# A change to a kernel

A Trainium2 kernel in raw Bass. Each change is traced through the code before it is run; then its result is given, and at the end why.

## The inputs

From the reference program:

~~~python
D_MODEL = 1024
BATCH = 1
SEQ = 256
DEPTH = 2
N_A = DEPTH // 2
N_B = DEPTH - N_A
N_DENSE = (DEPTH + 1) // 2
N_MOE = DEPTH // 2
GLA_HEADS = 4
GLA_DK = D_MODEL // 2 // GLA_HEADS
GLA_DV = D_MODEL // GLA_HEADS
GLA_QK = GLA_HEADS * GLA_DK
GLA_V = GLA_HEADS * GLA_DV
GLA_GATE_RANK = 16
GLA_GATE_NORM = 16.0
GLA_CHUNK = 64
GLA_IN = 2 * GLA_QK + GLA_V + GLA_GATE_RANK + GLA_V
SB_HEADS = 8
SB_HEAD_DIM = D_MODEL // SB_HEADS
SB_BLOCK = 128
FFN_DIM = 2816
N_EXPERTS = 8
TOP_K = 2
EXPERT_DIM = 3584
RMS_EPS = 1e-6
HEAD_DIM = 64
A_HEADS = 16
A_WIDTH = A_HEADS * HEAD_DIM
DILATED_PAIRS = ((128, 1), (512, 4), (2048, 16))
B_HEADS = D_MODEL // (2 * HEAD_DIM)
B_QK_WIDTH = 2 * B_HEADS * HEAD_DIM
B_V_DIM = 2 * HEAD_DIM
B_WIDTH = B_HEADS * B_V_DIM
IN_WIDTHS = (A_WIDTH, A_WIDTH, A_WIDTH, A_WIDTH,
             B_QK_WIDTH, B_QK_WIDTH, B_WIDTH, B_WIDTH,
             D_MODEL, D_MODEL)
IN_TOTAL = sum(IN_WIDTHS)
ROPE_THETA = 500000.0
ROPE_DIM = HEAD_DIM // 4
def setup_inputs(seed=0):
    out = dict(first_inputs(seed))
    for name, value in second_inputs(seed + 1).items():
        if name != "x":
            out[name + "_2"] = value
    return out
def setup_inputs(seed=0):
    import zlib
    import numpy as np
    out = dict(_drawn_inputs(seed))
    spreads = {}
    factors = {'norm_w_2': 3.996, 'lambda_k1_2': 3.127, 'subln_w_2': 8.0}
    for name, (base, spread) in spreads.items():
        noise = np.random.default_rng([zlib.crc32(name.encode()), seed]).standard_normal(out[name].shape)
        drawn = base * np.exp(spread * noise) if base else spread * noise
        out[name] = jnp.asarray(drawn.astype(out[name].dtype))
    for name, factor in factors.items():
        out[name] = (out[name] * factor).astype(out[name].dtype)
    return out
~~~

## The kernel

This version passes the check below. Parts that the changes do not touch are left out, as marked.

~~~python
import math
from contextlib import ExitStack, nullcontext
import concourse.bass as bass
from concourse import mybir
F32 = mybir.dt.float32
F32R = mybir.dt.float32r
I32 = mybir.dt.int32
ALU = mybir.AluOpType
ACT = mybir.ActivationFunctionType
AX = mybir.AxisListType.X
P = 128
D = 1024
S = 256
TT = S // P
KC = D // P
# ... lines 16 to 18 left out
GLA_QK, GLA_V = GLA_H * GLA_DK, GLA_H * GLA_DV
# ... lines 20 to 29 left out
A_H, A_HD = 16, 64
B_H, B_HD = 8, 64
NEG = -1e30
SLOT = 4 * 512
SPLIT = 3
LINE = 512
FIRST, SECOND = slice(0, SLOT // 2), slice(SLOT // 2, SLOT)
RING, RING_WIDE = 2, 4
MOE_RING = 7
G_ATTN0, G_FFN0, G_KV, G_ATTN1, G_FFN1, G_HY0, G_HY1 = (KC * i for i in range(7))
G_BGATE = 7 * KC
G_HEAD = G_BGATE + GLA_H
# ... lines 42 to 51 left out
def room(ctx, nc, name, shape, dt=F32):
# ... lines 53 to 59 left out
        self.sem = ctx.enter_context(nc.semaphore(name))
        self.base = 0
    def at(self, n):
        return self.base + n
    def close(self, n):
        self.base += n
class Sems:
    def __init__(self, K, names):
        self.of = {}
# ... lines 69 to 75 left out
    def at(self, name, n):
        return self.of[name].at(n)
    def close(self, **counts):
        for name, n in counts.items():
            self.of[name].close(n)
class Stream:
    def __init__(self, nc, ctx, prefix, high, low):
        self.nc, self.ctx, self.prefix, self.high, self.low = nc, ctx, prefix, high, low
        self.rounded = ctx.enter_context(nc.semaphore(prefix + "rounded"))
# ... lines 85 to 87 left out
        self.used = ctx.enter_context(nc.semaphore(prefix + "used"))
        self.landing = {}
        self.landed = {}
        self.last = {}
        self.tiles = []
        self.parts = {}
        self.issued = 0
        self.cursor = {"act": 0, "dve": 0}
        self.taken = 0
        self.slot = 0
        self.first_half = None
    def sem(self, slot):
        if slot not in self.landing:
            self.landing[slot] = self.ctx.enter_context(self.nc.semaphore(f"{self.prefix}landed_{slot}"))
            self.landed[slot] = 0
        return self.landing[slot]
# ... lines 104 to 108 left out
        parts = parts_of(memory)
        self.parts[n] = (parts, self.last[name] + 1 if name in self.last else 0)
        self.last[name] = n
# ... lines 112 to 117 left out
        (dst, src), = self.parts.pop(0)[0]
# ... lines 119 to 131 left out
    def round_tile(self, act, place, memory, landed, value, before, first_half=None):
# ... lines 133 to 159 left out
    def operand(self, place, cols):
        return self.high[:, place, cols], self.low[:, place, cols]
# ... lines 162 to 167 left out
def build(nc, I, out, stop=None, cap=CAP):
    with ExitStack() as ctx:
        K = Core()
        K.nc, K.I, K.ctx, K.cap = nc, I, ctx, cap
        K.block = ctx.enter_context(nc.Block())
        def sb(name, shape, dt=F32):
            return room(ctx, nc, name, shape, dt)
        K.h = sb("h", [P, TT, D])
        K.xT = (sb("xT_high", [P, KC, S], F32R), sb("xT_low", [P, KC, S], F32R))
        K.xn = sb("xn", [P, TT, D])
        K.ring = sb("ring", [P, RING, SLOT])
        high, low = sb("w_high", [P, SPLIT, SLOT], F32R), sb("w_low", [P, SPLIT, SLOT], F32R)
        K.consts = sb("consts_sb", [P, N_CONST])
        K.gains = sb("gains_sb", [P, N_GAINS])
        K.stat, K.sums, K.sums2 = sb("stat", [P, 4, TT]), sb("sums", [P, 2, TT]), sb("sums_again", [P, 2, TT])
        K.rstd, K.rstd1 = sb("rstd", [P, TT]), sb("rstd_first", [P, TT])
        K.bank = [ctx.enter_context(nc.psum_tensor(f"bank{i}", [P, 512], F32)) for i in range(8)]
        K.W = Stream(nc, ctx, "w_", high, low)
        K.s_x00, K.s_x01, K.s_half, K.s_x1, K.s_ident, K.s_consts, K.s_out = (ctx.enter_context(nc.semaphore(n)) for n in ("x_loaded_00", "x_loaded_01", "first_half_landed", "x_loaded_1", "ident_loaded", "consts_loaded", "out_stored"))
        K.mm, K.evac_act, K.evac_dve = (Sem(nc, ctx, n) for n in ("matmul", "evac_act", "evac_dve"))
        K.norm = {n: Sem(nc, ctx, n) for n in ("sumsq", "var", "std", "rstd", "xT_psum", "xT_high", "xT_low", "rowed", "sumsq2", "chain_norm", "std2",
                                               "h_scaled", "scaled_first", "scaled")}
        K.norm["chain"] = K.norm["chain_norm"]
        K.wr = tuple(sb("route_w_" + n, [P, KC, N_EXPERTS], F32R) for n in ("high", "low"))
        K.s_wr_high, K.s_wr_low = (ctx.enter_context(nc.semaphore("route_w_" + n)) for n in ("rounded", "rest"))
        K.gains_twice = sb("gains_twice", [P, KC])
        K.s_twice = ctx.enter_context(nc.semaphore("gains_twice"))
        K.w_router = sb("w_router", [P, KC, N_EXPERTS])
        K.s_router = ctx.enter_context(nc.semaphore("moe_router_loaded"))
        K.s_rows = ctx.enter_context(nc.semaphore("rows_loaded"))
        K.row_of_norm, K.row_last = sb("row_of_norm", [P, D]), sb("row_last", [P, D])
        K.lam_in = sb("lam_in", [P, 2, 4, B_HD])
        K.sems = {}
# ... lines 201 to 205 left out
        K.hy = K.sems
        K.const = lambda name: K.consts[:, C_AT[name][0]:C_AT[name][0] + C_AT[name][1]]
        K.ident = K.const("ident")
        K.slots = [(i, K.ring[:, i, :]) for i in range(RING)]
        before_hybrid = ctx.enter_context(ExitStack())
        wide = room(before_hybrid, nc, "ring_wide", [P, RING_WIDE - RING, SLOT], F32)
        K.slots_wide = K.slots + [(RING + i, wide[:, i, :]) for i in range(RING_WIDE - RING)]
        plan_weights(K)
        load_inputs(K)
        turn = gla(K, start_turn(K))
        with ExitStack() as shared:
# ... lines 217 to 219 left out
            turn = stick_breaking(K, turn)
        turn = moe(K, turn)
        before_hybrid.close()
        turn = hybrid(K, 0, turn)
# ... lines 224 to 228 left out
        def _(act):
            act.dma_start(K.ident, K.I["consts"][:, 0:P]).then_inc(K.s_ident, 16)
            act.dma_start(K.gains[:], K.I["gains"]).then_inc(K.s_ident, 16)
# ... lines 232 to 247 left out
def start_turn(K):
    turn = Turn(K, [(K.gains[:, G_ATTN0:G_ATTN0 + KC], K.xT)], ((4, 5), (6, 7)), lambda n, t: (K.s_x1 if n else (K.s_x00, K.s_x01)[t], 16))
    with nullcontext(K.block) as block:
        @block.tensor
        def _(pe):
            pe.wait_ge(K.s_ident, 32)
            turn.pe(pe, 0)
# ... lines 255 to 262 left out
        def _(dve):
            dve.wait_ge(K.s_ident, 32)
            K.nc.vector.tensor_tensor(K.gains_twice[:], K.gains[:, G_LAST:G_LAST + KC], K.gains[:, G_HY0:G_HY0 + KC], ALU.mult).then_inc(K.s_twice, 1)
            turn.dve(dve, 0)
            K.W.prepare(dve, "dve", 1)
    return turn
def store(K, out):
    with nullcontext(K.block) as block:
        @block.sync
        def _(sync):
            dst = out.rearrange("b (t p) d -> p (b t) d", p=P)
            for n, t in ((0, 0), (0, 1), (1, 0), (1, 1)):
                cols = slice(512 * n, 512 * (n + 1))
                sync.wait_ge(K.norm["scaled" if t else "scaled_first"].sem, n + 1)
                sync.dma_start(dst[:, t, cols], K.h[:, t, cols]).then_inc(K.s_out, 16)
            sync.wait_ge(K.s_out, 64)
def tile_parts(src):
    return lambda dst: [(dst, src)]
def plan_proj(K, name, n, slots, head=False, given=0):
    at = list(range(K.W.taken, K.W.taken + given))
    at += [K.W.plan(slots, tile_parts(K.I[name][2 * j + half])) for j, half in tile_order(n, head)[given:]]
    return at[::2]
def step_order(n):
    order = [("guA", 0), ("guB", 0)]
# ... lines 287 to 300 stand in the diff
def wait_projected_before(K, eng, beside):
    eng.wait_ge(K.evac_act.sem, beside.act_before)
    eng.wait_ge(K.evac_dve.sem, beside.dve_before)
class Turn:
    def __init__(self, K, targets, banks, ready):
        self.K, self.targets, self.banks, self.ready, self.nt = K, targets, banks, ready, len(targets)
        self.base = {}
        for name, n in (("sumsq", 4), ("var", 1), ("std", 1), ("rstd", 1), ("xT_psum", 4), ("xT_high", 4 * self.nt), ("xT_low", 4 * self.nt)):
            sem = K.norm[name]
            self.base[name] = sem.base
            sem.close(n)
    def wait(self, eng, name, n):
        eng.wait_ge(self.K.norm[name].sem, self.base[name] + n)
    def part(self, n, j, t):
        return 2 * self.nt * n + 2 * j + t + 1
    def operand(self, eng, n, t, j=0):
        self.wait(eng, "xT_low", self.part(n, j, t))
    def scaled(self, eng):
        self.wait(eng, "rstd", 1)
    def pe(self, pe, n):
        K = self.K
# ... lines 322 to 329 left out
    def act(self, act, n):
        K = self.K
        for j, (_, dst) in enumerate(self.targets):
            for t in range(TT):
# ... lines 334 to 337 left out
                for c in range(4):
                    last = K.nc.scalar.activation(self.piece(dst[0], n, t, c), K.bank[self.banks[n][t]][:, c * P:(c + 1) * P], ACT.Copy,
                                                  scale=self.gain(j, n, c))
                last.then_inc(K.norm["xT_high"].sem, 1)
    def dve(self, dve, n):
        K = self.K
        for j, (_, dst) in enumerate(self.targets):
# ... lines 345 to 351 left out
    def squares(self, act, n):
        K = self.K
# ... lines 354 to 357 left out
    def act_rest(self, act):
        self.root(act)
    def dve_rest(self, dve):
        self.inverse(dve)
    def late(self, dve):
        pass
    def total(self, dve):
        self.wait(dve, "sumsq", 4)
        self.K.nc.vector.scalar_tensor_tensor(out=self.K.stat[:, 0, :], in0=self.K.sums[:, 0, :], scalar=EPS * D, in1=self.K.sums[:, 1, :],
                                              op0=ALU.add, op1=ALU.add).then_inc(self.K.norm["var"].sem, 1)
# ... lines 368 to 372 left out
        self.K.nc.vector.reciprocal(self.K.rstd[:], self.K.stat[:, 1, :]).then_inc(self.K.norm["rstd"].sem, 1)
# ... lines 374 to 381 left out
        K = self.K
# ... lines 383 to 386 left out
    def total(self, dve):
        self.times_row(dve, 1, (0,))
        Turn.total(self, dve)
    def scale_first(self, act):
        K = self.K
# ... lines 392 to 396 left out
        K = self.K
        self.wait(dve, "rowed", 2)
        K.nc.vector.tensor_scalar(K.h[:, 1, 0:512], K.h[:, 1, 0:512], K.rstd[:, 1:2], None, ALU.mult).then_inc(K.norm["scaled"].sem, 1)
        K.nc.vector.scalar_tensor_tensor(out=K.h[:, 1, 512:D], in0=K.h[:, 1, 512:D], scalar=K.rstd[:, 1:2], in1=self.row[:, 512:D],
                                         op0=ALU.mult, op1=ALU.mult).then_inc(K.norm["scaled"].sem, 1)
# ... lines 402 to 410 left out
        K = self.K
# ... lines 412 to 417 left out
        K = self.K
# ... lines 419 to 423 left out
        K, n = self.K, 0
# ... lines 425 to 440 left out
        K = self.K
# ... lines 442 to 444 left out
        K.nc.vector.tensor_tensor(K.rstd[:], K.stat[:, 3, :], K.rstd1[:], ALU.mult).then_inc(K.norm["rstd"].sem, 1)
    def act_rest(self, act):
        self.root(act)
        self.squares_again(act, 0)
        self.squares_again(act, 1)
        self.root_again(act)
    def dve_rest(self, dve):
        self.times_row(dve, 0)
        self.times_row(dve, 1)
        self.inverse(dve)
        self.inverse_again(dve)
# ... lines 456 to 458 left out
        K = self.K
# ... lines 460 to 463 left out
def tile_order(n, head):
    first = [(0, 0), (1, 0), (0, 1), (1, 1)] if head else [(0, 0), (0, 1), (1, 0), (1, 1)]
    return first + [(j, half) for j in range(2, n) for half in range(2)]
def project(K, blocks, lhs, dst=None, head=None, tail=None, lhs_ready=(), target=lambda j: 0):
    nc, W = K.nc, K.W
    n, first = len(blocks), W.taken
    assert blocks[0] == first
    W.taken += 2 * n
    lhs = lhs if isinstance(lhs, list) else [lhs] * n
    add = dst is None
    if add:
        assert n == 2
        dst = lambda j, t: K.h[:, t, 512 * j:512 * (j + 1)]
    order = tile_order(n, head)
    with nullcontext(K.block) as block:
        @block.sync
        def _(sync):
            W.issue(sync)
# ... lines 482 to 548 left out
def added(K):
    base = (K.evac_act.base, K.evac_dve.base)
    return lambda n, t: ((K.evac_dve if t else K.evac_act).sem, base[t] + n + 1)
# ... lines 552 to 556 left out
        last = matmul3(nc, bank[:], tuple(x[:, kk, t * P:(t + 1) * P] for x in lhs), W.operand(place, slice(k * 512, (k + 1) * 512)),
                       start=(kk == 0), stop=(kk == KC - 1))
    return last
def transposes(nc, K, bank, srcs, width=P):
    for j, src in enumerate(srcs):
        last = nc.tensor.transpose(bank[:, j * width:(j + 1) * width], src, K.ident)
    return last
def gla(K, head):
    nc, W, B = K.nc, K.W, K.bank
    first, first_out = K.t_gla[0], K.t_gla_out[0]
    order = tile_order(6, True)
    assert first == W.taken == 0 and first_out == 12
    W.taken += 16
    with ExitStack() as ctx:
        def sb(name, shape):
            return room(ctx, nc, name, shape, F32)
        def sem(name):
            return K.ctx.enter_context(nc.semaphore(name))
        U = sb("gla_u", [P, TT, 2 * GLA_QK + 2 * GLA_V])
# ... lines 576 to 598 left out
        flat = lambda x: x[:].rearrange("p h s -> p (h s)")
# ... lines 600 to 603 left out
        ev = Sems(K, ("w_lr_high", "w_lr_low", "diag", "rows_psum", "rows", "lr", "lrT", "sigmoid", "z", "ln", "b", "exp", "end", "endexp", "qk_turned", "qd", "turned", "pT", "score", "masked", "values_out", "state", "silu",
                      "values", "squared", "head_var", "head_std", "yb", "ogT", "oT_high", "merged", "chain_b", "chain", "out"))
# ... lines 606 to 616 left out
        def projected(eng, j):
            eng.wait_ge(K.evac_act.sem, in_act + j + 1)
            eng.wait_ge(K.evac_dve.sem, in_dve + j + 1)
        with nullcontext(K.block) as block:
# ... lines 621 to 763 left out
            def _(act):
# ... lines 765 to 770 left out
                def tiles(upto):
                    W.prepare(act, "act", upto)
                def block_out(j):
                    act.wait_ge(K.mm.sem, K.mm.at(j + 1))
                    nc.scalar.activation(U[:, 0, 512 * j:512 * (j + 1)], B[(2 * j) % 4][:], ACT.Copy, scale=K.rstd[:, 0:1]).then_inc(K.evac_act.sem, 1)
# ... lines 776 to 778 left out
                def squares(g, t):
                    act.wait_ge(ev["values"], ev.at("values", out_index(g, t)))
                    for hd in heads(g):
                        nc.scalar.activation(K.xn[:, t, hd * GLA_DV:(hd + 1) * GLA_DV], pair(B[O_BANK[g, t]])[:, hd % 2, :], ACT.Square,
                                             accum_out=stat_at(0, g, t, hd % 2)).then_inc(ev["squared"], 1)
# ... lines 784 to 786 left out
                def silu(g):
# ... lines 788 to 790 left out
                def y_high(g, t):
                    act.wait_ge(ev["ogT"], ev.at("ogT", out_index(g, t)))
                    act.wait_ge(W.used, 11 + g)
                    for c in range(2):
                        ins = nc.scalar.activation(K.xT[0][:, 4 * g + c:4 * g + 4:2, t * P:(t + 1) * P], quad(B[YT_BANK[g, t]])[:, c:4:2, :], ACT.Copy,
                                                   scale=K.gains[:, G_HEAD + c:G_HEAD + c + 1])
# ... lines 797 to 810 left out
                nc.scalar.activation(rows[:], B[5][0:GLA_RANK, 0:S], ACT.Copy).then_inc(ev["rows"], 1)
# ... lines 812 to 814 left out
                then(nc.scalar.activation(flat(ab), flat(ab), ACT.Exp, scale=-1.0))
                nc.scalar.activation(flat(ab), flat(ab), ACT.Ln, bias=1.0).then_inc(ev["ln"], 1)
                tiles(8)
                block_out(2)
                tiles(9)
                act.wait_ge(ev["b"], ev.at("b", 1))
                nc.scalar.activation(flat(eb), flat(ab), ACT.Exp, scale=1.0 / GATE_NORM).then_inc(ev["exp"], 1)
# ... lines 822 to 830 stand in the diff
                squares(0, 0)
                block_out(4)
                squares(0, 1)
                tiles(13)
                root(0)
                silu(0)
                squares(1, 0)
# ... lines 838 to 851 left out
            def _(dve):
# ... lines 853 to 858 left out
                def tiles(upto):
                    W.prepare(dve, "dve", upto)
                def block_out(j):
                    dve.wait_ge(W.used, order.index((j, 1)) + 1)
                    nc.vector.tensor_scalar(U[:, 1, 512 * j:512 * (j + 1)], B[(2 * j + 1) % 4][:], K.rstd[:, 1:2], None, ALU.mult).then_inc(K.evac_dve.sem, 1)
# ... lines 864 to 934 left out
                nc.vector.tensor_tensor_scan(flat(ab), reset[:], flat(za), 0.0, ALU.mult, ALU.add).then_inc(ev["b"], 1)
                dve.wait_ge(ev["b"], ev.at("b", 1))
                ch = lambda x: flat(x).rearrange("p (n c) -> p n c", c=GLA_C)
                nc.vector.tensor_tensor(ch(za), ch(ab)[:, :, GLA_C - 1:GLA_C].broadcast_to([P, GLA_H * N_CHUNK, GLA_C]), ch(ab),
                                        ALU.subtract).then_inc(ev["end"], 1)
                block_out(2)
                tiles(9)
                for g in range(2):
                    dve.wait_ge(ev["qk_turned"], ev.at("qk_turned", 2 * g + 1))
                    dve.wait_ge(ev["exp"], ev.at("exp", 1))
                    nc.vector.scalar_tensor_tensor(out=two(qd, g), in0=B[4 + 2 * g][:], scalar=GLA_DK ** -0.5, in1=two(eb, g),
                                                   op0=ALU.mult, op1=ALU.mult).then_inc(ev["qd"], 1)
                for g in range(2):
                    dve.wait_ge(ev["qk_turned"], ev.at("qk_turned", 2 * g + 2))
                    dve.wait_ge(ev["exp"], ev.at("exp", 2))
                    nc.vector.tensor_tensor(two(ki, g), B[5 + 2 * g][:], two(enb, g), ALU.mult).then_inc(ev["qd"], 1)
# ... lines 951 to 959 stand in the diff
                tiles(11)
                next_state(1, 0)
                next_state(1, 1)
                next_state(0, 2)
                tiles(12)
                block_out(4)
# ... lines 966 to 980 left out
                add(0, 1)
                tail.dve(dve, 0)
                add(1, 0)
                add(1, 1)
# ... lines 985 to 991 stand in the diff
    nc, W, B = K.nc, K.W, K.bank
    N, first = FFN_STEPS, W.taken
    W.taken += 3 * N
    number = K.t_ffn
    with ExitStack() as ctx:
# ... lines 997 to 1001 left out
        tail = Turn(K, [(K.gains[:, G_KV:G_KV + KC], K.xT), (K.gains[:, G_ATTN1:G_ATTN1 + KC], K.xq)], ((4, 5), (6, 7)),
                    lambda n, t: (f["added"], first_added + 2 * n + t + 1))
        with nullcontext(K.block) as block:
            @block.sync
            def _(sync):
                W.issue(sync)
            @block.tensor
            def _(pe):
# ... lines 1010 to 1021 left out
                def turn(c):
                    pe.wait_ge(f["hid"], f.at("hid", 2 * c + 2))
                    if c >= 2:
                        pe.wait_ge(f["hT"], f.at("hT", c - 1))
                    transposes(nc, K, B[6 + c % 2], [hid[:, c % 2, t, part * P:(part + 1) * P] for part in range(2) for t in range(TT)]).then_inc(f["tp"], 1)
# ... lines 1027 to 1089 left out
            def _(dve):
                def low_turned(c):
                    dve.wait_ge(f["high"], f.at("high", c + 1))
                    flat = [x[:, c % 2, :, :].rearrange("p f s -> p (f s)") for x in hT]
# ... lines 1094 to 1104 left out
                for c in range(N):
# ... lines 1106 to 1111 left out
                    for t in range(TT):
                        dve.wait_ge(f["silu"], f.at("silu", 2 * c + t + 1))
# ... lines 1114 to 1118 left out
                    if 0 < c < N - 1:
                        W.prepare(dve, "dve", number["dn", c - 1] + 1 + SPLIT)
                low_turned(N - 1)
                add(0, 0)
                add(0, 1)
                W.prepare(dve, "dve", number["dn", N - 2] + 1 + SPLIT)
                add(1, 0)
                tail.dve(dve, 0)
# ... lines 1127 to 1182 stand in the diff
                        transposes(nc, K, B[b], [U[:, t, at + hd * P:at + (hd + 1) * P] for hd in (2 * i, 2 * i + 1) for t in range(TT)]).then_inc(e["turned"], 1)
# ... lines 1184 to 1293 stand in the diff
    return K.I["hy0_tiles"][2 * j + half]
def pair_tile(K, pair, u):
    return K.I["moe_tiles"][bass.ds(pair, 1), u].rearrange("e p n -> (e p) n")
class ExpertSems:
    def __init__(self, nc, ctx, prefix, stream, first, value, start):
        (self.sel, self.gath, self.xh, self.xg, self.silu, self.hid, self.tp, self.hh, self.hT, self.ya, self.yv, self.gps,
         self.gst, self.sc, self.add, self.half) = (
            ctx.enter_context(nc.semaphore(prefix + n)) for n in
# ... lines 1302 to 1307 left out
def moe(K, head):
    nc, W, B = K.nc, K.W, K.bank
    E, N, PAIRS = N_EXPERTS, MOE_STEPS, N_PAIRS
    STEPS = 2 * N
    order = step_order(STEPS)
# ... lines 1313 to 1315 left out
    with ExitStack() as ctx:
        def sb(name, shape, dt=F32):
            return room(ctx, nc, "moe_" + name, shape, dt)
# ... lines 1319 to 1322 left out
        for u in order:
            W.plan(slots, tile_parts(pair_tile(K, 0, number[u])))
        run0 = W.tiles[first:]
        per_slot = {}
        for kind, c in order:
            name = run0[number[kind, c]][1]
            per_slot[name] = per_slot.get(name, 0) + 16
        with nullcontext(K.block) as block:
            @block.sync
            def _(sync):
                sync.wait_ge(W.used, K.t_sb_out[0] + 1)
                W.issue(sync, W.cursor["dve"])
        posm = sb("slot_of", [P, TT, E + 2])
        gate = sb("gate", [P, TT, E + 2])
        table = sb("table", [1, E + 1], I32)
        sel = sb("sel", [P, TT, 2 * P], F32R)
        selT = sb("selT", [P, S], F32R)
        slot_gate = sb("slot_gate", [P, 1])
        rows = (sb("rows_high", [P, TT, D], F32R), sb("rows_low", [P, TT, D], F32R))
        xg = (sb("x_high", [P, KC, 2 * P], F32R), sb("x_low", [P, KC, 2 * P], F32R))
# ... lines 1343 to 1354 left out
        def gather(pe, G, n, turned):
            pe.wait_ge(G.sel, n + 1)
            pe.wait_ge(K.s_xn, TT)
            for g, b in enumerate(GATHERED):
                if g == 3 and turned is not None:
                    pe.wait_ge(G.hT, turned)
                for k in (2 * g, 2 * g + 1):
                    parts = [(i, t) for t in range(TT) for i in range(2)]
# ... lines 1363 to 1413 left out
            def turn(s):
                pe.wait_ge(G.hid, n * STEPS + s + 1)
                transposes(nc, K, turn_bank(s), [hid[:, s % 2, f * P:(f + 1) * P] for f in range(2)]).then_inc(G.tp, 1)
# ... lines 1417 to 1676 left out
        def sb(name, shape):
            return room(ctx, nc, "route_" + name, shape, F32)
# ... lines 1679 to 1691 left out
            def _(sync):
                K.W.issue(sync, K.W.cursor["dve"])
# ... lines 1694 to 1776 left out
BEFORE_A, BESIDE_A, BESIDE_B = (QA, KA, VA), (QB, KB, ZA, ZB, VB), (GA, GB)
# ... lines 1778 to 1818 left out
    def close(self):
        for sem in (self.K.mm, self.K.evac_act, self.K.evac_dve):
            sem.close(self.n)
# ... lines 1822 to 1843 left out
            def _(sync):
                W.issue(sync, W.cursor["dve"])
            @block.tensor
            def _(pe):
                head.pe(pe, 0)
            @block.scalar
            def _(act):
                act.wait_ge(K.s_twice, 1)
                head.act(act, 0)
                head.squares(act, 0)
            @block.vector
            def _(dve):
                dve.wait_ge(K.s_rows, 176)
                dve.wait_ge(K.s_twice, 1)
                head.dve(dve, 0)
    with ExitStack() as ctx:
        attention = ctx.enter_context(ExitStack())
        def sb(name, shape, dt=F32, ctx=attention):
            return room(ctx, nc, f"hy{layer}_{name}", shape, dt)
# ... lines 1863 to 1886 left out
        def close(**counts):
            for name, n in counts.items():
                E[name].close(n)
# ... lines 1890 to 1892 left out
        def take_q(act, dst, g, n, bank):
            wait(act, "qk_turned", 2 * n + 1)
            nc.scalar.activation(dst(2, 2 * g), B[bank][:], ACT.Copy).then_inc(E["q_out"].sem, 1)
        def take_k(dve, dst, g, n, bank):
            wait(dve, "qk_turned", 2 * n + 2)
            nc.vector.tensor_copy(dst(2, 2 * g), B[bank][:]).then_inc(E["k_out"].sem, 1)
# ... lines 1899 to 1913 left out
            def _(sync):
                W.issue(sync)
# ... lines 1916 to 1924 left out
                def turn(h):
                    wait(pe, "weights", h + 1)
                    if h:
                        wait(pe, "pT", h)
                    transposes(nc, K, B[1], [pc[:, h % 2, i * P:(i + 1) * P] for i in range(3)]).then_inc(E["turned"].sem, 1)
# ... lines 1930 to 2107 left out
            def _(sync):
                W.issue(sync)
            @block.tensor
            def _(pe):
                def score(h):
                    for m in range(2):
                        if h:
                            wait(pe, "masked", 4 * (h - 1) + 2 * m + 2)
                        scores(B[m], b_q, b_k, h, 64 * m).then_inc(E["score"].sem, 1)
                def turn(h):
                    wait(pe, "weights", h + 1)
                    if h:
                        wait(pe, "pT", h)
                    transposes(nc, K, B[2], [pc[:, h % 2, i * P:(i + 1) * P] for i in range(3)]).then_inc(E["turned"].sem, 1)
# ... lines 2122 to 2256 left out
            def _(sync):
                W.issue(sync)
            @block.tensor
            def _(pe):
                def turn(src, j, bank):
                    t, hf = j // 2, j % 2
                    transposes(nc, K, B[bank], [src[:, t, (4 * hf + c) * P:(4 * hf + c + 1) * P] for c in range(4)]).then_inc(E["turned"].sem, 1)
# ... lines 2264 to 2491 left out
~~~

## The check

Each version is built for the chip and then run in the instruction-level simulator with its race detector on. The run must end, and the outputs must be finite and agree with the reference within bounds. A version can fail by a data race, a semaphore race, a deadlock, NaN or inf, wrong values, a read of memory that it has not written, or a refusal by the build. The simulator fills memory that was never written with NaN and refuses most reads of bytes that still belong to an earlier tile.

## Change 1, to the kernel above

~~~diff
--- before.py
+++ after.py
@@ -287,14 +287,14 @@
     for c in range(1, n):
         order += [("guA", c), ("guB", c), ("dn", c - 1)]
     return order + [("dn", n - 1)]
+SB_BLOCKS = ((0, 0), (1, D), (3, 512), (4, D + 512), (2, 2 * D), (5, 2 * D + 512))
 def plan_weights(K):
     I, wide = K.I, K.slots_wide
     K.t_gla = plan_proj(K, "gla_in_tiles", 6, wide, True)
     K.t_gla_out = plan_proj(K, "gla_out_tiles", 2, wide, True)
     K.t_ffn = {u: K.W.plan(wide, tile_parts(I["ffn_tiles"][i])) for i, u in enumerate(step_order(FFN_STEPS))}
-    sb_in = plan_proj(K, "sb_in_tiles", 6, wide, True)
-    K.t_sb = [sb_in[:3], sb_in[3:]]
-    K.t_sb_out = plan_proj(K, "sb_out_tiles", 2, wide)
+    K.t_sb = [K.W.plan(wide, tile_parts(I["sb_in_tiles"][2 * SB_BLOCKS[j][0] + half])) for j, half in tile_order(6, True)]
+    K.t_sb_out = plan_proj(K, "sb_out_tiles", 2, wide, True)
 def wait_all(eng, waits):
     for sem, n in waits:
         eng.wait_ge(sem, n)
@@ -822,9 +822,9 @@
                 nc.scalar.activation(flat(enb), flat(ab), ACT.Exp, scale=-1.0 / GATE_NORM).then_inc(ev["exp"], 1)
                 act.wait_ge(ev["end"], ev.at("end", 1))
                 nc.scalar.activation(flat(za), flat(za), ACT.Exp, scale=1.0 / GATE_NORM).then_inc(ev["endexp"], 1)
-                tiles(10)
                 block_out(3)
                 ke_out(0)
+                tiles(10)
                 tiles(11)
                 ke_out(1)
                 tiles(12)
@@ -951,9 +951,9 @@
                 dve.wait_ge(ev["endexp"], ev.at("endexp", 1))
                 for g in range(2):
                     nc.vector.tensor_tensor(two(ke, g), B[5 + 2 * g][:], two(za, g), ALU.mult).then_inc(ev["qd"], 1)
-                tiles(10)
                 masked(0)
                 block_out(3)
+                tiles(10)
                 masked(1)
                 next_state(0, 0)
                 next_state(0, 1)
@@ -985,7 +985,7 @@
         K.mm.close(6)
         K.evac_act.close(8)
         K.evac_dve.close(8)
-        ev.close(exp=2, z=1, ln=1, silu=2, values=4, oT_high=4, head_var=2, head_std=2, squared=8, score=2, qk_turned=4, yb=8,
+        ev.close(exp=2, z=1, ln=1, silu=2, values=4, oT_high=4, head_var=2, head_std=2, squared=8, score=2, qk_turned=4, yb=8, out=3,
                  chain=4, chain_b=2, turned=2, pT=2, masked=2, values_out=6, sigmoid=1, merged=4)
     return tail
 def ffn(K, head):
@@ -1127,56 +1127,65 @@
                 add(1, 1)
     f.close(gu=N, silu=2 * N, hid=2 * N, tp=N, high=N, hT=N, down=3, added=4)
     return tail
-def staged(n, stages):
-    for i in range(n + max(lag for lag, _ in stages)):
-        for lag, f in stages:
-            if 0 <= i - lag < n:
-                f(i - lag)
 def stick_breaking(K, head):
     nc, B, W = K.nc, K.bank, K.W
     W3 = 3 * P
+    first, first_out = K.t_sb[0], K.t_sb_out[0]
+    order, out_order = tile_order(6, True), tile_order(2, True)
+    assert first == W.taken and first_out == first + 12
+    W.taken += 16
     with ExitStack() as ctx:
         def sb(name, shape):
             return room(ctx, nc, name, shape, F32)
-        def sem(name):
-            return K.ctx.enter_context(nc.semaphore("sb_" + name))
         U, xq = K.sb_u, K.xq
-        lhs = [K.xT, xq, K.xT]
-        project(K, K.t_sb[0], lhs, lambda j, t: U[:, t, D * j:D * j + 512], head=head, target=lambda j: j % 2)
+        oT = xq
+        lhs = [K.xT, xq, K.xT, xq, K.xT, K.xT]
+        dst = lambda j, t: U[:, t, SB_BLOCKS[j][1]:SB_BLOCKS[j][1] + 512]
         kT, qT = sb("sb_kT", [P, SB_H, S]), sb("sb_qT", [P, SB_H, S])
         la = sb("sb_la", [P, 2, 2, W3])
-        keep = sb("sb_keep", [P, 2, 2, W3])
+        drop = sb("sb_drop", [P, 2, 2, W3])
         mw = sb("sb_mw", [P, 2, 2, W3])
         beta = sb("sb_beta", [P, 2, 2, W3])
         e = Sems(K, ("turned", "q_out", "k_out", "score", "abs", "expn", "ln", "zp", "keep", "mkeep", "beta", "stay", "logw", "exp", "weights", "values",
-                     "oT_high", "oT"))
+                     "oT_high", "oT", "out"))
         SC = SB_HD ** -0.5
-        beside = Beside(K, K.t_sb[1], lambda j, t: U[:, t, D * j + 512:D * (j + 1)], (B[6], B[7]), lhs)
-        order = [("turn", 0), ("score", 0), ("tile", 0), ("turn", 1), ("tile", 1), ("score", 1), ("stay", 0), ("tile", 2), ("stay", 1),
-                 ("tile", 3), ("values", 0), ("turn", 2), ("score", 2), ("tile", 4), ("values", 1), ("turn", 3), ("score", 3),
-                 ("tile", 5), ("stay", 2), ("stay", 3), ("values", 2), ("values", 3)]
-        oT = xq
-        assert order.index(("values", 0)) > order.index(("tile", 3))
+        in_act, in_dve = K.evac_act.base, K.evac_dve.base
+        tail = Turn(K, [(K.gains[:, G_FFN1:G_FFN1 + KC], K.xT)], ((4, 5), (6, 7)),
+                    lambda n, t: ((K.evac_dve.sem, in_dve + 6 + n + 1) if t else (K.evac_act.sem, in_act + 6 + n + 1)))
+        VALUES_BANK = (4, 5, 6, 7)
+        STAY_BANK = (4, 6, 6, 4)
         flat = lambda x, i: x[:, i % 2, :, :].rearrange("p h w -> p (h w)")
         mask2 = K.const("sbmask").unsqueeze(1).broadcast_to([P, 2, W3])
-        def walk(**parts):
-            for what, i in order:
-                parts[what](i)
+        def projected(eng, j):
+            eng.wait_ge(K.evac_act.sem, in_act + j + 1)
+            eng.wait_ge(K.evac_dve.sem, in_dve + j + 1)
         with nullcontext(K.block) as block:
             @block.sync
             def _(sync):
                 W.issue(sync)
             @block.tensor
             def _(pe):
+                def tile_in(v, t):
+                    j, half = order[v]
+                    if j >= 2 and half == 0:
+                        evac, base = ((K.evac_act, in_act), (K.evac_dve, in_dve))[t]
+                        pe.wait_ge(evac.sem, base + j - 1)
+                    if j < 2:
+                        if half == 0 and (j, t) != (0, 0):
+                            pe.wait_ge(*head.ready(1, j))
+                        head.operand(pe, half, t, j)
+                    last = block_half(nc, B[(2 * j + t) % 4], lhs[j], W, (first + v) % SPLIT, t, half, pe, first + v + 1)
+                    if t == 1:
+                        last.then_inc(W.used, 1)
+                    elif half == 1:
+                        last.then_inc(K.mm.sem, 1)
                 def turn(i):
-                    if i == 0:
-                        wait_projected_before(K, pe, beside)
+                    if i % 2 == 0:
+                        projected(pe, i)
+                        projected(pe, i + 1)
                     if i == 2:
-                        pe.wait_ge(K.evac_act.sem, K.evac_act.at(2))
-                        pe.wait_ge(K.evac_dve.sem, K.evac_dve.at(2))
-                    if i >= 2:
-                        pe.wait_ge(e["oT"], e.at("oT", i - 1))
-                    if i:
+                        pe.wait_ge(e["logw"], e.at("logw", 2))
+                    if i % 2:
                         pe.wait_ge(e["q_out"], e.at("q_out", i))
                         pe.wait_ge(e["k_out"], e.at("k_out", i))
                     for b, at in ((5, D), (4, 0)):
@@ -1184,110 +1193,274 @@
                 def score(i):
                     pe.wait_ge(e["q_out"], e.at("q_out", i + 1))
                     pe.wait_ge(e["k_out"], e.at("k_out", i + 1))
-                    if i:
-                        pe.wait_ge(e["beta"], e.at("beta", 2 * i))
+                    if i == 2:
+                        pe.wait_ge(e["logw"], e.at("logw", 4))
+                    if i % 2:
+                        pe.wait_ge(e["zp"], e.at("zp", 2 * i))
                     for g in range(2):
-                        z, h = B[g], 2 * i + g
+                        z, h = B[6 + g], 2 * i + g
                         nc.tensor.matmul(z[:, 0:S], kT[:, h, 0:P], qT[:, h, :], start=True, stop=True)
                         nc.tensor.matmul(z[:, S:W3], kT[:, h, P:S], qT[:, h, P:S], start=True, stop=True).then_inc(e["score"], 1)
                 def stay(i):
                     pe.wait_ge(e["mkeep"], e.at("mkeep", i + 1))
-                    if i:
-                        pe.wait_ge(e["logw"], e.at("logw", 2 * i))
+                    if i == 0:
+                        pe.wait_ge(e["k_out"], e.at("k_out", 2))
+                        pe.wait_ge(e["q_out"], e.at("q_out", 2))
+                    if i == 1 or i == 2:
+                        pe.wait_ge(e["zp"], e.at("zp", 4 * i))
+                    if i == 3:
+                        pe.wait_ge(e["oT"], e.at("oT", 2))
                     for g in range(2):
-                        b, m = B[2 + g], mw[:, i % 2, g, :]
+                        b, m = B[STAY_BANK[i] + g], mw[:, i % 2, g, :]
                         nc.tensor.matmul(b[:, 0:S], K.const("later"), m[:, 0:S], start=True, stop=True, skip_group_check=True)
                         nc.tensor.matmul(b[:, P:S], K.const("ones"), m[:, S:W3], start=False, stop=True, skip_group_check=True)
                         nc.tensor.matmul(b[:, S:W3], K.const("later"), m[:, S:W3], start=True, stop=True, skip_group_check=True).then_inc(e["stay"], 1)
                 def values(i):
                     pe.wait_ge(e["weights"], e.at("weights", i + 1))
-                    pe.wait_ge(e["k_out"], e.at("k_out", min(i + 2, 4)))
-                    if i:
-                        pe.wait_ge(e["oT"], e.at("oT", i))
-                    if i == 2:
-                        pe.wait_ge(K.evac_act.sem, K.evac_act.at(3))
-                        pe.wait_ge(K.evac_dve.sem, K.evac_dve.at(3))
+                    projected(pe, 4 + i // 2)
+                    if i < 2:
+                        pe.wait_ge(e["k_out"], e.at("k_out", 4))
+                        pe.wait_ge(e["q_out"], e.at("q_out", 4))
                     for g in range(2):
-                        h, b, x = 2 * i + g, B[4][:, g * S:(g + 1) * S], mw[:, i % 2, g, :]
+                        h, b, x = 2 * i + g, B[VALUES_BANK[i]][:, g * S:(g + 1) * S], mw[:, i % 2, g, :]
                         v = U[:, :, 2 * D + h * P:2 * D + (h + 1) * P]
                         nc.tensor.matmul(b, v[:, 0, :], x[:, 0:S], start=True, stop=True, skip_group_check=True)
                         last = nc.tensor.matmul(b[:, P:S], v[:, 1, :], x[:, S:W3], start=False, stop=True, skip_group_check=True)
                     last.then_inc(e["values"], 1)
-                walk(turn=turn, score=score, stay=stay, values=values, tile=lambda v: beside.pe(pe, v))
+                def tile_out(j, half, t):
+                    tile = first_out + out_order.index((j, half))
+                    pe.wait_ge(e["oT"], e.at("oT", 2 * half + 2))
+                    if half == 0:
+                        projected(pe, 4 + j)
+                    return block_half(nc, B[2 * j + t], oT, W, tile % SPLIT, t, half, pe, tile + 1)
+                for v in range(4):
+                    tile_in(v, 0)
+                    tile_in(v, 1)
+                    if v == 0:
+                        head.pe(pe, 1)
+                tile_in(4, 0)
+                turn(0)
+                tile_in(4, 1)
+                score(0)
+                tile_in(5, 0)
+                turn(1)
+                tile_in(5, 1)
+                score(1)
+                tile_in(6, 0)
+                tile_in(6, 1)
+                tile_in(7, 0)
+                stay(0)
+                tile_in(7, 1)
+                stay(1)
+                tile_in(8, 0)
+                turn(2)
+                tile_in(8, 1)
+                score(2)
+                tile_in(9, 0)
+                turn(3)
+                tile_in(9, 1)
+                score(3)
+                tile_in(10, 0)
+                values(0)
+                values(1)
+                tile_in(10, 1)
+                tile_in(11, 0)
+                stay(2)
+                tile_in(11, 1)
+                stay(3)
+                tile_out(0, 0, 0)
+                tile_out(0, 0, 1).then_inc(W.used, 1)
+                tile_out(1, 0, 0)
+                values(2)
+                values(3)
+                tile_out(0, 1, 0).then_inc(e["out"], 1)
+                tile_out(0, 1, 1).then_inc(e["out"], 1)
+                tile_out(1, 0, 1).then_inc(W.used, 2)
+                tail.pe(pe, 0)
+                tile_out(1, 1, 0).then_inc(e["out"], 1)
+                tile_out(1, 1, 1).then_inc(W.used, 1)
             @block.scalar
             def _(act):
-                def turn(i):
+                def tiles(upto):
+                    W.prepare(act, "act", first + upto)
+                def block_out(j):
+                    act.wait_ge(K.mm.sem, K.mm.at(j + 1))
+                    nc.scalar.activation(dst(j, 0), B[(2 * j) % 4][:], ACT.Copy, scale=K.rstd[:, 0:1]).then_inc(K.evac_act.sem, 1)
+                def take_q(i):
                     act.wait_ge(e["turned"], e.at("turned", 2 * i + 1))
                     nc.scalar.activation(qT[:, 2 * i:2 * i + 2, :].rearrange("p h s -> p (h s)"), B[5][:], ACT.Copy).then_inc(e["q_out"], 1)
-                def score(i):
-                    for g in range(2):
-                        act.wait_ge(e["score"], e.at("score", 2 * i + g + 1))
-                        if i >= 2:
-                            act.wait_ge(e["keep"], e.at("keep", i - 1))
-                        nc.scalar.activation(la[:, i % 2, g, :], B[g][:, 0:W3], ACT.Abs, scale=SC).then_inc(e["abs"], 1)
-                    act.wait_ge(e["abs"], e.at("abs", 2 * i + 2))
+                def size(i):
+                    act.wait_ge(e["zp"], e.at("zp", 2 * i + 2))
+                    if i >= 2:
+                        act.wait_ge(e["keep"], e.at("keep", i - 1))
+                    nc.scalar.activation(flat(la, i), flat(beta, i), ACT.Abs).then_inc(e["abs"], 1)
+                def exp_of_size(i):
+                    act.wait_ge(e["abs"], e.at("abs", i + 1))
                     nc.scalar.activation(flat(la, i), flat(la, i), ACT.Exp, scale=-1.0).then_inc(e["expn"], 1)
+                def log(i):
                     act.wait_ge(e["expn"], e.at("expn", i + 1))
                     nc.scalar.activation(flat(la, i), flat(la, i), ACT.Ln, bias=1.0).then_inc(e["ln"], 1)
-                def stay(i):
+                def weight(i):
                     act.wait_ge(e["logw"], e.at("logw", 2 * i + 2))
                     nc.scalar.activation(flat(beta, i), flat(beta, i), ACT.Exp).then_inc(e["exp"], 1)
-                def values(i):
+                def o_high(i):
                     act.wait_ge(e["values"], e.at("values", i + 1))
-                    nc.scalar.activation(oT[0][:, 2 * i:2 * i + 2, :].rearrange("p h s -> p (h s)"), B[4][:], ACT.Copy).then_inc(e["oT_high"], 1)
-                W.prepare(act, "act", beside.first + SPLIT)
-                walk(turn=turn, score=score, stay=stay, values=values, tile=lambda v: beside.act(act, v))
+                    nc.scalar.activation(oT[0][:, 2 * i:2 * i + 2, :].rearrange("p h s -> p (h s)"), B[VALUES_BANK[i]][:], ACT.Copy).then_inc(e["oT_high"], 1)
+                tiles(3)
+                head.squares(act, 1)
+                head.act(act, 1)
+                tiles(4)
+                head.act_rest(act)
+                head.scaled(act)
+                tiles(5)
+                block_out(0)
+                tiles(6)
+                block_out(1)
+                tiles(7)
+                take_q(0)
+                tiles(8)
+                size(0)
+                take_q(1)
+                block_out(2)
+                size(1)
+                exp_of_size(0)
+                exp_of_size(1)
+                log(0)
+                log(1)
+                tiles(9)
+                tiles(10)
+                block_out(3)
+                weight(0)
+                weight(1)
+                tiles(11)
+                take_q(2)
+                tiles(12)
+                size(2)
+                take_q(3)
+                block_out(4)
+                size(3)
+                exp_of_size(2)
+                exp_of_size(3)
+                log(2)
+                log(3)
+                tiles(13)
+                o_high(0)
+                o_high(1)
+                tiles(14)
+                block_out(5)
+                weight(2)
+                weight(3)
+                tiles(15)
+                tiles(16)
+                o_high(2)
+                o_high(3)
+                act.wait_ge(K.s_router, 16)
+                nc.scalar.activation(K.wr[0][:], K.w_router[:], ACT.Copy).then_inc(K.s_wr_high, 1)
+                tail.act(act, 0)
+                tail.squares(act, 0)
             @block.vector
             def _(dve):
-                def turn(i):
+                def tiles(upto):
+                    W.prepare(dve, "dve", first + upto)
+                def block_out(j):
+                    dve.wait_ge(W.used, first + order.index((j, 1)) + 1)
+                    nc.vector.tensor_scalar(dst(j, 1), B[(2 * j + 1) % 4][:], K.rstd[:, 1:2], None, ALU.mult).then_inc(K.evac_dve.sem, 1)
+                def take_k(i):
                     dve.wait_ge(e["turned"], e.at("turned", 2 * i + 2))
                     nc.vector.tensor_copy(kT[:, 2 * i:2 * i + 2, :].rearrange("p h s -> p (h s)"), B[4][:]).then_inc(e["k_out"], 1)
-                def score(i):
-                    dve.wait_ge(e["abs"], e.at("abs", 2 * i + 2))
+                def scaled(i):
                     if i >= 2:
-                        dve.wait_ge(e["beta"], e.at("beta", 2 * i - 2))
+                        dve.wait_ge(e["weights"], e.at("weights", i - 1))
                     for g in range(2):
-                        ins = nc.vector.tensor_scalar(keep[:, i % 2, g, :], B[g][:, 0:W3], SC, 0.0, ALU.mult, ALU.max)
-                    ins.then_inc(e["zp"], 1)
-                    dve.wait_ge(e["zp"], e.at("zp", i + 1))
+                        dve.wait_ge(e["score"], e.at("score", 2 * i + g + 1))
+                        nc.vector.tensor_scalar(beta[:, i % 2, g, :], B[6 + g][:, 0:W3], SC, None, ALU.mult).then_inc(e["zp"], 1)
+                def dropped(i):
                     dve.wait_ge(e["ln"], e.at("ln", i + 1))
-                    nc.vector.scalar_tensor_tensor(out=flat(keep, i), in0=flat(keep, i), scalar=-1.0, in1=flat(la, i),
-                                                   op0=ALU.mult, op1=ALU.subtract).then_inc(e["keep"], 1)
+                    nc.vector.scalar_tensor_tensor(out=flat(drop, i), in0=flat(beta, i), scalar=0.0, in1=flat(la, i),
+                                                   op0=ALU.max, op1=ALU.add).then_inc(e["keep"], 1)
                     dve.wait_ge(e["keep"], e.at("keep", i + 1))
                     if i >= 2:
                         dve.wait_ge(e["values"], e.at("values", i - 1))
-                    nc.vector.tensor_tensor(mw[:, i % 2, :, :], keep[:, i % 2, :, :], mask2, ALU.mult).then_inc(e["mkeep"], 1)
-                    if i >= 2:
-                        dve.wait_ge(e["weights"], e.at("weights", i - 1))
-                    for g in range(2):
-                        nc.vector.scalar_tensor_tensor(out=beta[:, i % 2, g, :], in0=B[g][:, 0:W3], scalar=SC, in1=keep[:, i % 2, g, :],
-                                                       op0=ALU.mult, op1=ALU.add).then_inc(e["beta"], 1)
-                def stay(i):
-                    dve.wait_ge(e["beta"], e.at("beta", 2 * i + 2))
+                    nc.vector.tensor_tensor(mw[:, i % 2, :, :], drop[:, i % 2, :, :], mask2, ALU.mult).then_inc(e["mkeep"], 1)
+                    nc.vector.tensor_tensor(flat(beta, i), flat(beta, i), flat(drop, i), ALU.subtract).then_inc(e["beta"], 1)
+                def stayed(i):
+                    dve.wait_ge(e["beta"], e.at("beta", i + 1))
                     for g in range(2):
                         dve.wait_ge(e["stay"], e.at("stay", 2 * i + g + 1))
-                        nc.vector.tensor_tensor(beta[:, i % 2, g, :], beta[:, i % 2, g, :], B[2 + g][:, 0:W3], ALU.add).then_inc(e["logw"], 1)
+                        nc.vector.tensor_tensor(beta[:, i % 2, g, :], beta[:, i % 2, g, :], B[STAY_BANK[i] + g][:, 0:W3], ALU.subtract).then_inc(e["logw"], 1)
+                def weighed(i):
                     dve.wait_ge(e["exp"], e.at("exp", i + 1))
                     nc.vector.tensor_tensor(mw[:, i % 2, :, :], beta[:, i % 2, :, :], mask2, ALU.mult).then_inc(e["weights"], 1)
-                def values(i):
+                def o_low(i):
                     dve.wait_ge(e["oT_high"], e.at("oT_high", i + 1))
                     high, low = (x[:, 2 * i:2 * i + 2, :].rearrange("p h s -> p (h s)") for x in oT)
-                    nc.vector.tensor_tensor(low, B[4][:], high.bitcast(F32), ALU.subtract).then_inc(e["oT"], 1)
-                W.prepare(dve, "dve", beside.first + SPLIT)
-                walk(turn=turn, score=score, stay=stay, values=values, tile=lambda v: beside.dve(dve, v))
-        beside.close()
-        e.close(turned=8, q_out=4, k_out=4, score=8, ln=4, exp=4, values=4, weights=4, oT_high=4)
-        tail = Turn(K, [(K.gains[:, G_FFN1:G_FFN1 + KC], K.xT)], ((4, 5), (6, 7)), added(K))
-        with nullcontext(K.block) as block:
-            @block.scalar
-            def _(act):
-                act.wait_ge(K.s_router, 16)
-                nc.scalar.activation(K.wr[0][:], K.w_router[:], ACT.Copy).then_inc(K.s_wr_high, 1)
-            @block.vector
-            def _(dve):
+                    nc.vector.tensor_tensor(low, B[VALUES_BANK[i]][:], high.bitcast(F32), ALU.subtract).then_inc(e["oT"], 1)
+                def add(j, t):
+                    if j and t:
+                        dve.wait_ge(W.used, first_out + 4)
+                    else:
+                        dve.wait_ge(e["out"], e.at("out", 2 * j + t + 1))
+                    x = K.h[:, t, 512 * j:512 * (j + 1)]
+                    nc.vector.tensor_tensor(x, B[2 * j + t][:], x, ALU.add).then_inc((K.evac_dve if t else K.evac_act).sem, 1)
+                tiles(3)
+                head.total(dve)
+                head.dve(dve, 1)
+                tiles(4)
+                head.dve_rest(dve)
+                head.scaled(dve)
+                tiles(5)
+                block_out(0)
+                tiles(6)
+                block_out(1)
+                tiles(7)
+                take_k(0)
+                scaled(0)
+                tiles(8)
+                take_k(1)
+                scaled(1)
+                block_out(2)
+                dropped(0)
+                dropped(1)
+                tiles(9)
+                stayed(0)
+                tiles(10)
+                stayed(1)
+                block_out(3)
+                weighed(0)
+                weighed(1)
+                tiles(11)
+                take_k(2)
+                scaled(2)
+                tiles(12)
+                take_k(3)
+                scaled(3)
+                block_out(4)
+                dropped(2)
+                dropped(3)
+                tiles(13)
+                o_low(0)
+                o_low(1)
+                tiles(14)
+                stayed(2)
+                stayed(3)
+                block_out(5)
+                weighed(2)
+                weighed(3)
+                tiles(15)
+                tiles(16)
+                o_low(2)
+                o_low(3)
                 dve.wait_ge(K.s_wr_high, 1)
                 nc.vector.tensor_tensor(K.wr[1][:], K.w_router[:], K.wr[0][:].bitcast(F32), ALU.subtract).then_inc(K.s_wr_low, 1)
-        project(K, K.t_sb_out, oT, tail=tail, lhs_ready=[(e["oT"], e.at("oT", 4))])
+                add(0, 0)
+                add(0, 1)
+                tail.dve(dve, 0)
+                add(1, 0)
+                add(1, 1)
+        K.mm.close(6)
+        K.evac_act.close(8)
+        K.evac_dve.close(8)
+        e.close(turned=8, q_out=4, k_out=4, score=8, ln=4, exp=4, values=4, weights=4, oT_high=4, out=3)
     return tail
 def next_tile(K, u):
     j, half = tile_order(20, True)[u]
~~~

### Trace

1. The diff in order.
- `plan_weights`: `SB_BLOCKS` is new. `K.t_sb` becomes a flat list of 12 tiles, and `sb_out_tiles` is planned with `head=True`.
- `gla` act and dve: `tiles(10)` moves behind `block_out(3)`, on act behind `ke_out(0)` too.
- `gla` close: `out=3` is added.
- `stick_breaking` is rewritten. Input projection, attention and output projection share one block, with projection in banks 0-3 and attention in banks 4-7. `keep` becomes `drop` with its sign flipped, and `oT` is `xq`. `W.used`, `mm`, `evac_*`, `abs`, `zp`, `beta` and `out` get new counts.
- `moe` is not touched.

2. Do the columns and left operands still match? Old block j of `sb_in[:3]` went to `U` offset D*j, and of `sb_in[3:]` to D*j+512. `SB_BLOCKS` gives tile 0→0, 1→D, 3→512, 4→D+512, 2→2D, 5→2D+512. The `lhs` list `[xT, xq, xT, xq, xT, xT]` gives k xT, q xq, v xT. This closes.

3. Signs. Beta first holds z = SC·score, and la = ln(1+exp(-|z|)). Drop is max(z,0)+la = softplus(z), where the old keep was its negative. Then beta-drop equals the old beta, and subtracting the stay sum equals adding the old negative one. The values agree. Dve reads drop only behind `dve.wait_ge(e["keep"], ...)`, and `size` reads beta behind `zp`. Overwriting beta follows `ln`, hence the Abs.

4. Banks 4-7, each reuse.
- `turn(0)` in 5 and 4: v=0 and v=1 waited for `xT_low` of every (j,t) of half 0, so the head's data is consumed. `turn(1)` waits for `q_out`/`k_out` 1.
- `stay(0)` in 4 and 5 waits for `k_out`/`q_out` 2. `turn(2)` waits for `logw` 2, and `turn(3)` for count 3.
- `values(0)` in 4 and `values(1)` in 5 wait for `k_out`/`q_out` 4. `stay(3)` waits for `oT` 2.
- Banks 6 and 7: `score(0)` follows v=2 and v=3, which wait for half 1; `score(1)` waits for `zp` 2; `stay(1)` for `zp` 4; `score(2)` for `logw` 4; `score(3)` for `zp` 6; `stay(2)` for `zp` 8. `values(2)` waits for `weights` 3, which follows `stayed(3)` on dve.
Only dve reads the score banks now, so `zp` covers each read.

5. Banks 0-3. Block j=2 in banks 0 and 1 waits for count 1 of act (t=0) or dve (t=1), which is `block_out(0)`. Block 5 waits for count 4, which is `block_out(3)`. `tile_out(0,0,·)` waits `projected(4)`, and `tile_out(1,0,·)` waits `projected(5)`. Each bank holds one open group, so no start flag clears another's bits.

6. Deadlock? Rounding tile first+n needs use of tile n-3.
- First: `tiles(4)` needs v=0, issued before `head.pe(pe, 1)`.
- Middle: `tiles(12)` needs v=8, whose (8,1) follows `turn(2)`. That waits for `logw` 2 and blocks 2 and 3, all earlier on act and dve. `dropped(2)` waits for values 1, and `values(0)` needs `block_out(4)`, which precedes `dropped(2)` on dve.
- Last: `tiles(16)` needs used first+13, given by `tile_out(0, 0, 1).then_inc(W.used, 1)` ahead of `values(2)`. `weighed(3)` stands before `tiles(15)`.
No cycle appears.

7. `W.used` at the end: tile 12 gives first+13. The half-1 tile 14 gives nothing. `tile_out(1, 0, 1).then_inc(W.used, 2)` gives first+15 and the last gives first+16. Tile 13's place is thus not released early. `add(1,1)` waits first_out+4, which fits. `out` makes 3 in both phases, and the two `out=3` closes keep the shared base right.

8. Who else waits on these counts? The unchanged `moe` has `sync.wait_ge(W.used, K.t_sb_out[0] + 1)` and then `W.issue(sync, W.cursor["dve"])`. This gates the first expert-weight DMAs. `MOE_RING` is 7 and the wide ring has 4 slots, so three slots of 8 KiB per partition would have to come from somewhere. The lines that define `slots` are left out. `moe` runs after the `shared` stack and the `stick_breaking` stack have closed, so a room taken there falls on released bytes: 24 KiB is exactly the size of `sb_u` ([P, 2, 3072] fp32), the likely first resident of the shared stack.

9. What did that wait mean before? The old output projection had `lhs_ready=[(e["oT"], e.at("oT", 4))]`, so first_out+1 meant that all four `values` were done and `U`, `mw` and `beta` were dead. Now PE issues `tile_out(0, 0, 1).then_inc(W.used, 1)`, then `tile_out(1, 0, 0)`, and only then `values(2)` and `values(3)`. The first output tile waits only for `oT` 2. So first_out+1 is reached while `values(2)` still has to read `U[:, :, 2D+512:...]` and `mw`.

10. Could another wait order the DMA behind `values(3)`? Slots of the old ring need their last tiles rounded, up to tile first+15. That rounding needs used first+13 and stands before `o_high(2)` and `o_low(2)`, so it does not wait for `values(2)`. A fresh slot has no earlier tile to wait for. With the slots over `sb_u`, row t=0's v columns for heads 4-7 are bytes 10240-12287, inside the second 8 KiB slot. The Trainium skill's overview says engines run in parallel and meet only through semaphores, and its DMA page gives the completion semaphore as the ordering a DMA has. Nothing printed orders this write after PE's read.

11. Could the slots lie on bytes already dead, such as kT or la? Those sit above `sb_u` and `xq` in the stack, so a first room in `moe` would not reach them. Over `xq` the old code would have raced too, since the output projection reads it to the end. The overlay on `sb_u` is the reading that fits the old gate, though the address lines are not printed.

12. `gla`'s moved `tiles(10)`: `block_out(3)` needs only tiles before index 8, and tile 9's rounding needs used 7. Delaying it blocks no printed wait, though PE's order there is not printed.

13. Weighing. The rewritten phase orders its own banks, buffers and counts. The gate in `moe` kept its number while its meaning changed: it now opens before the last two `values`. The forecast is a data race between the expert-weight DMA and PE's reads of the v columns of `sb_u`, with wrong values only as its later effect. The doubt left is where the unseen `slots` lie.

Verdict before the run: it fails with a data race (chance of passing: 24 in 100).

### Result

The version failed with a data race.

~~~text
RaceCondition: Single-core race (core 0)
WRITE(moe_ring) without proper synchronization with prior op READ(sb_u) which is PE instruction #1783, but this WRITE is only synchronized with PE instructions through #1770. The current op is SDMA packets on HWDGE queue of SP (qSPDynamicHW) engines 0,1,2,3,4,5,6,7,8,9,10,11,12,13,14,15 (#89 on engine 0).
Prior Instruction I-3276 :  PE Matmult wait:S[evac_dve]>=14 out=[dt.float32@bank6_set:[[512, 128], [1, 256]]] in=[dt.float32@sb_mw_set:[[1536, 128], [1, 256]], dt.float32@sb_u_set+2560:[[6144, 128], [1, 128]]] start_tensor_calc=True stop_tensor_calc=True tile_size=(128, 128) tile_position=(0, 0) 
Current Instruction I-3742 :  SP DMACopy out=[dt.float32@moe_ring_set+2048:[[6144, 128], [1, 2048]]] in=[dt.float32@in_moe_tiles_set+1310720:[[2048, 128], [1, 2048]]] queue=qSPDynamicHW mode=Copy oob_is_err=True cce_op=AluOpType.bypass single_packet=False ant_dge_precooked=True  update:S[w_landed_5]+=16
~~~

## Why change 1 failed

Another version passed the same check. Against the failing version:

~~~diff
--- before.py
+++ after.py
@@ -1503,7 +1503,7 @@
         with nullcontext(K.block) as block:
             @block.sync
             def _(sync):
-                sync.wait_ge(W.used, K.t_sb_out[0] + 1)
+                sync.wait_ge(W.used, K.t_sb_out[0] + 3)
                 W.issue(sync, W.cursor["dve"])
         posm = sb("slot_of", [P, TT, E + 2])
         gate = sb("gate", [P, TT, E + 2])
~~~

The message names SP's write to `moe_ring` (I-3742) and a PE read of `sb_u` (I-3276). The read's column offset 2560 = 2·1024+512, output bank 6 and `evac_dve>=14` identify `values(2)`, head 4, t=0. The write covers elements 2048 to 4095 of a 6144-element row; on the same base it covers columns 2560 to 2687.

`moe` lets SP load after `sync.wait_ge(W.used, K.t_sb_out[0] + 1)`. Formerly the output projection started behind all four `oT`, so that count implied `values` was finished. The change issues `tile_out(0, 0, 1).then_inc(W.used, 1)`, then `tile_out(1, 0, 0)`, then `values(2)` and `values(3)`. The count first_out+1 therefore arrives earlier than the last reads: the DMA is synchronized through PE #1770, the read is #1783.

The repair waits for +3, which only `tile_out(1, 0, 1).then_inc(W.used, 2)` supplies, after both `values`. Matmuls complete in program order, as the TensorE skill page states, so this cures the race.

The deciding rule is in the code: the count must follow the last read of the overlaid bytes. A chip could be harmed too: DMA and PE run in parallel, ordered only by semaphores (skill pages); not run.

The trace in hindsight. Steps 8 to 10 decided it: the unchanged gate in `moe` opens before `values(2)`. One false phrase, step 9: "The first output tile waits only for `oT` 2". `tile_out` with half 0 also has `projected(pe, 4 + j)`, and `block_half` takes a weight-tile count; neither waits for `values(2)`, so the conclusion stands. The overlay of three slots on `sb_u` in steps 8, 10 and 11 was a guess, since the `slots` lines are left out. The message settles it: `moe_ring` has 6144 elements per partition, three slots of 2048, and the conflicting write is the second slot. Step 11's stack order of `xq` and `kT` also rests on unseen lines.

To carry over. When a phase is reordered so that a progress count is raised earlier, check every unchanged wait on that count, in other functions too, for buffers it was silently protecting, above all bytes that a later allocation reuses for a DMA.
